# A change to a kernel

A Trainium2 kernel in Tile. Each change is traced through the code before it is run; then its result is given, and at the end why.

## The inputs

From the reference program:

~~~python
D_MODEL = 1024
BATCH = 1
SEQ = 512
DEPTH = 1
PLE_DIM = 256
ML_HEADS = 4
ML_DQK = 128
ML_DV = 256
ML_CONV = 4
ML_CHUNK = 64
SW_Q_HEADS = 16
SW_KV_HEADS = 4
SW_HEAD_DIM = 64
SW_WINDOW = 128
D_FF = 4 * D_MODEL
EPS = 1e-6
ML_QK_W = ML_HEADS * ML_DQK
ML_V_W = ML_HEADS * ML_DV
SW_Q_W = SW_Q_HEADS * SW_HEAD_DIM
SW_KV_W = SW_KV_HEADS * SW_HEAD_DIM
SPLIT_SIZES = (2 * ML_QK_W, ML_V_W, ML_V_W, 2 * ML_HEADS, SW_Q_W, SW_KV_W, SW_KV_W, D_MODEL, D_MODEL)
N_IN = sum(SPLIT_SIZES)
kernel_name = "hybrid_mlstm_swa_sink_parallel_block"
_drawn_inputs = setup_inputs
def setup_inputs(seed: int = 0) -> dict:
    key = jax.random.key(seed)
    ks = jax.random.split(key, 20)
    f32 = jnp.float32
    nrm = lambda k, shape, s: jax.random.normal(k, shape, f32) * s
    gain = lambda k, shape: 1.0 + 0.05 * jax.random.normal(k, shape, f32)
    b_if = jnp.concatenate([
        0.1 * jax.random.normal(ks[3], (DEPTH, ML_HEADS), f32),
        3.0 + 0.5 * jax.random.normal(ks[4], (DEPTH, ML_HEADS), f32),
    ], axis=-1)
    return {
        "x": jax.random.normal(ks[0], (BATCH, SEQ, D_MODEL), f32),
        "p": jax.random.normal(ks[1], (DEPTH, BATCH, SEQ, PLE_DIM), f32),
        "norm_mix_g": gain(ks[2], (DEPTH, D_MODEL)),
        "w_in": nrm(ks[5], (DEPTH, D_MODEL, N_IN), D_MODEL ** -0.5),
        "conv_qk": nrm(ks[6], (DEPTH, ML_CONV, 2 * ML_QK_W), ML_CONV ** -0.5),
        "b_if": b_if,
        "mlstm_norm_g": gain(ks[7], (DEPTH, ML_V_W)),
        "sinks": nrm(ks[8], (DEPTH, SW_Q_HEADS), 0.5),
        "w_branch_a": nrm(ks[9], (DEPTH, ML_V_W, D_MODEL), ML_V_W ** -0.5),
        "w_branch_b": nrm(ks[10], (DEPTH, SW_Q_W, D_MODEL), SW_Q_W ** -0.5),
        "w_out": nrm(ks[11], (DEPTH, D_MODEL, D_MODEL), D_MODEL ** -0.5),
        "norm_mlp_g": gain(ks[12], (DEPTH, D_MODEL)),
        "w_up": nrm(ks[13], (DEPTH, D_MODEL, D_FF), D_MODEL ** -0.5),
        "w_down": nrm(ks[14], (DEPTH, D_FF, D_MODEL), D_FF ** -0.5),
        "norm_ple_g": gain(ks[15], (DEPTH, D_MODEL)),
        "w_ple_gate": nrm(ks[16], (DEPTH, D_MODEL, D_MODEL), D_MODEL ** -0.5),
        "w_ple_proj": nrm(ks[17], (DEPTH, PLE_DIM, D_MODEL), PLE_DIM ** -0.5),
        "final_norm_g": gain(ks[18], (D_MODEL,)),
    }
def setup_inputs(seed=0):
    import zlib
    import numpy as np
    out = dict(_drawn_inputs(seed))
    spreads = {}
    factors = {'mlstm_norm_g': 3.946, 'sinks': 24.968, 'norm_ple_g': 26.211}
    for name, (base, spread) in spreads.items():
        noise = np.random.default_rng([zlib.crc32(name.encode()), seed]).standard_normal(out[name].shape)
        drawn = base * np.exp(spread * noise) if base else spread * noise
        out[name] = __import__('jax').numpy.asarray(drawn.astype(out[name].dtype))
    for name, factor in factors.items():
        out[name] = (out[name] * factor).astype(out[name].dtype)
    return out
~~~

## The kernel

This version passes the check below.

~~~python
from contextlib import ExitStack
import numpy as np
import concourse.bass as bass
import concourse.tile as tile
from concourse import mybir
from concourse._compat import with_exitstack
from concourse.masks import make_identity
F32 = mybir.dt.float32
F32R = mybir.dt.float32r
AF = mybir.ActivationFunctionType
ALU = mybir.AluOpType
AX = mybir.AxisListType
P = 128
S = 512
D = 1024
NT = S // P
KT = D // P
EPS = 1e-6
NEG = -1e30
NH = 4
DV = 256
DFF = 4096
PLE = 256
NACT = 34
WB = 4
WRB = 4
LOOK = 2
LMB = 4
@with_exitstack
def block_kernel(
    ctx: ExitStack,
    tc: tile.TileContext,
    x: bass.AP,
    p: bass.AP,
    w_qkml: bass.AP,
    w_vml: bass.AP,
    w_o: bass.AP,
    w_vsif: bass.AP,
    w_qsw: bass.AP,
    w_ksw: bass.AP,
    w_ga: bass.AP,
    w_gb: bass.AP,
    w_a: bass.AP,
    w_b: bass.AP,
    w_out: bass.AP,
    w_up: bass.AP,
    w_down: bass.AP,
    w_pg: bass.AP,
    w_pp: bass.AP,
    g_mix: bass.AP,
    g_ml: bass.AP,
    g_mlp: bass.AP,
    g_ple: bass.AP,
    g_fin: bass.AP,
    conv: bass.AP,
    b_if: bass.AP,
    sinks: bass.AP,
    out: bass.AP,
):
    nc = tc.nc
    V, A, G, T = nc.vector, nc.scalar, nc.gpsimd, nc.tensor
    def pool(stack, name, **kw):
        return stack.enter_context(tc.tile_pool(name=name, bufs=1, reuse_waits="tile", **kw))
    PSUM = bass.MemoryType.PSUM
    st_s, st_a, st_p = ctx.enter_context(ExitStack()), ctx.enter_context(ExitStack()), ctx.enter_context(ExitStack())
    cp = pool(ctx, "cp")
    wp = pool(ctx, "wp")
    bp = pool(ctx, "bp")
    ap = pool(st_a, "ap")
    c1 = pool(st_s, "c1", side="right")
    sp = pool(st_s, "sp", side="right")
    pp = pool(st_p, "pp", space=PSUM)
    n_names = [0]
    def nm(s):
        n_names[0] += 1
        return f"{s}_{n_names[0]}"
    def ps_g():
        return pp.tile([P, 512], F32, tag="g", bufs=2, name=nm("psg"))
    def ps_t():
        return pp.tile([P, 512], F32, tag="t", bufs=2, name=nm("pst"))
    def ps_a():
        return pp.tile([P, 1024], F32, tag="a", bufs=2, name=nm("psa"))
    def four_a():
        a0, a1 = ps_a(), ps_a()
        return [a0[:, :512], a0[:, 512:], a1[:, :512], a1[:, 512:]]
    def act_f(n="f"):
        return ap.tile([P, 512], F32, tag="act", bufs=NACT, name=nm(n))
    def act_r(n="r"):
        return ap.tile([P, 512], F32R, tag="act", bufs=NACT, name=nm(n))
    def act_hl(n="s"):
        return [act_r(n), act_r(n)]
    def big_hl(n):
        hl = [bp.tile([P, KT, 512], F32R, tag="big", bufs=2, name=nm(n)) for _ in range(2)]
        return hl, [[t[:, k, :] for t in hl] for k in range(KT)]
    def tk(n):
        return sp.tile([P, NH * (DV + 1)], F32, tag="tk", bufs=4, name=nm(n))
    def tok_scratch(n="lm"):
        return sp.tile([P, D], F32, tag="lm", bufs=LMB, name=nm(n))
    def small(n, w, bufs=4):
        return cp.tile([P, w], F32, tag=f"{n}{w}", bufs=bufs, name=nm(n))
    def r32(t):
        return t.bitcast(F32)
    def split(dst, src, scale=None):
        if scale is None:
            done = A.copy(dst[0], src)
            V.tensor_sub(dst[1], src, r32(dst[0]))
            return done.ins
        else:
            A.activation(dst[0], src, AF.Copy, scale=scale)
            V.scalar_tensor_tensor(dst[1], src, scale, r32(dst[0]), ALU.mult, ALU.subtract)
    def load_raw(src, n):
        raw = wp.tile([P, 1024], F32, tag="wr", bufs=WRB, name=nm("wr"))
        nc.sync.dma_start(out=raw[:, :n], in_=src)
        return raw
    def load_w(src, n, dims, raw=None):
        if raw is None:
            raw = load_raw(src, n)
        parts = [wp.tile([P, 1024], F32R, tag=t, bufs=WB, name=nm(t))[:, :n] for t in ("wh", "wl")]
        split(parts, raw[:, :n])
        return [q.rearrange("p (k c) -> p k c", k=dims) for q in parts]
    def pairs(a, b):
        return [(a[0], b[0]), (a[0], b[1]), (a[1], b[0])]
    last_mm = [None]
    def chain(ps, ops, first, last, parts=False):
        for i, (l, r) in enumerate(ops):
            last_mm[0] = T.matmul(ps, l, r, start=first and i == 0, stop=last and i == len(ops) - 1, skip_group_check=parts)
    def quads(src, tags):
        t = []
        for i in range(len(tags)):
            if tags[i] == "wr":
                raw = wp.tile([P, 1024], F32, tag="wr", bufs=WRB, name=nm("wr"))[:, :1024]
            else:
                raw = sp.tile([P, 1024], F32, tag=tags[i], bufs=LMB if tags[i] == "lm" else 2, name=nm("wq"))
            nc.sync.dma_start(out=raw, in_=src[i])
            t.append(raw)
        return t
    def mm_T(ps, w, acts, first=True, last=True):
        ops = []
        for k in range(len(acts)):
            ops += pairs([q[:, k, :] for q in w], acts[k])
        chain(ps, ops, first, last)
    def mm_tok(ps, w, acts, m, first=True, last=True):
        ops = []
        for k in range(len(acts)):
            ops += pairs([q[:, m * P : (m + 1) * P] for q in acts[k]], [q[:, k, :] for q in w])
        chain(ps, ops, first, last)
    nc.scalar.preload_act_table_set("sqrt_and_others")
    ident = cp.tile([P, P], F32, name="ident")
    make_identity(nc, ident)
    ones = cp.tile([P, P], F32, name="ones")
    V.memset(ones, 1.0)
    eps_t = cp.tile([P, 1], F32, name="eps_t")
    V.memset(eps_t, EPS)
    zeros4 = c1.tile([4, P], F32, name="zeros4")
    V.memset(zeros4, 0.0)
    band = c1.tile([P, 2 * P], F32, name="band")
    G.memset(band, 0.0)
    G.affine_select(out=band, in_=band, pattern=[[1, 2 * P]], compare_op=ALU.is_gt, fill=NEG, base=0, channel_multiplier=-1)
    G.affine_select(out=band, in_=band, pattern=[[-1, 2 * P]], compare_op=ALU.is_ge, fill=NEG, base=P, channel_multiplier=1)
    tri = c1.tile([P, P], F32, name="tri")
    G.memset(tri, 0.0)
    G.affine_select(out=tri, in_=tri, pattern=[[1, P]], compare_op=ALU.is_ge, fill=NEG, base=0, channel_multiplier=-1)
    def cols(src, n, name, pool=cp):
        t = pool.tile([P, n], F32, name=name)
        nc.sync.dma_start(out=t, in_=src)
        return t
    xt = [tk("xt")[:, :D] for _ in range(NT)]
    def load_x(m, n=1):
        for c in range(n):
            o = slice(c * D // n, (c + 1) * D // n)
            nc.sync.dma_start(out=xt[m][:, o], in_=x[m * P : (m + 1) * P, o])
    grow = tok_scratch("grow")
    V.memset(grow, 0.0)
    nc.sync.dma_start(out=grow[:1, :], in_=g_mix)
    load_x(0, 2)
    vsif = [(0, 3), (3, 3), (6, 2)]
    wv = [load_raw(w_vsif[0, :, k0 * 264 : (k0 + n) * 264], n * 264) for k0, n in vsif]
    load_x(1)
    load_x(2)
    load_x(3)
    bif = c1.tile([P, 8], F32, name="bif")
    nc.sync.dma_start(out=bif, in_=b_if.broadcast_to([P, 8]))
    idle = ps_a()
    def stir(n):
        for i in range(n):
            tc.keep_in_program_order(T.matmul(idle[:, :P], ones, ones, start=True, stop=True))
    stir(9)
    gmix = ps_a()
    for c in range(2):
        T.matmul(gmix[:, c * 512 : (c + 1) * 512], ones, grow[:, c * 512 : (c + 1) * 512], start=True, stop=True)
    stir(4)
    def rstd_of(ss, n):
        w = ss.shape[1]
        sd = small("sd", w)
        A.activation(sd, ss, AF.Sqrt, bias=eps_t, scale=1.0 / n)
        rs = small("rs", w, 5)
        V.reciprocal(rs, sd)
        return rs
    xns = []
    def norm(m):
        xn = tok_scratch("xn")
        ss = small("ss", 1)
        A.activation(xn, xt[m], AF.Square, accum_out=ss)
        rs = rstd_of(ss, D)
        for c in range(2):
            o = slice(c * 512, (c + 1) * 512)
            V.scalar_tensor_tensor(xn[:, o], xt[m][:, o], rs, gmix[:, o], ALU.mult, ALU.mult)
        xns.append(xn)
    vs = []
    gt = c1.tile([P, NT, 8], F32, name="gt")
    h2, hT = big_hl("h")
    hf = []
    def turn(m):
        wide = ps_a() if m == NT - 1 else None
        for kq in range(2):
            ps = wide[:, kq * 512 : (kq + 1) * 512] if wide is not None else ps_t()
            for k in range(4):
                T.transpose(ps[:, k * P : (k + 1) * P], xns[m][:, kq * 512 + k * P : kq * 512 + (k + 1) * P], ident)
            done = split(
                [t[:, 4 * kq : 4 * kq + 4, m * P : (m + 1) * P] for t in h2],
                ps.rearrange("p (k c) -> p k c", k=4),
            )
        return done
    def values(m):
        ps = ps_g()
        for (k0, n), w in zip(vsif, wv):
            mm_tok(ps[:, :264], w, hT[k0 : k0 + n], m, first=k0 == 0, last=k0 == 6)
        t = sp.tile([P, 256], F32, tag="vs", bufs=4, name=nm("vs"))
        A.copy(t, ps[:, :256])
        vs.append(t)
        return V.tensor_add(gt[:, m, :], ps[:, 256:264], bif)
    norm(0)
    turn(0)
    wv = [load_w(None, n * 264, n, raw) for (_, n), raw in zip(vsif, wv)]
    norm(1)
    values(0)
    norm(2)
    turned = turn(1)
    with tc.issue_after(turned):
        norm(3)
    values(1)
    turn(2)
    turn(3)
    values(2)
    gate_in = values(3)
    def proj_T(wd, i, bank=ps_g):
        ps = bank()
        mm_T(ps, load_w(wd[i], KT * P, KT), hT)
        return ps
    HALF = [slice(0, 64), slice(64, 128)]
    kk, kl = [], []
    for i in range(2):
        ps = proj_T(w_ksw, i, ps_t)
        both = [act_r("kk"), act_r("kk")]
        low = [act_r("kl"), act_r("kl")]
        for ab in range(2):
            s, o = HALF[ab], HALF[1 - ab]
            A.copy(both[ab][s, :], ps[s, :])
            V.tensor_sub(low[ab][s, :], ps[s, :], r32(both[ab][s, :]))
            nc.sync.dma_start(out=r32(both[ab])[o, :], in_=r32(both[ab])[s, :])
            nc.sync.dma_start(out=r32(low[ab])[o, :], in_=r32(low[ab])[s, :])
        kk.append(both)
        kl.append(low)
    gml = cols(g_ml, KT, "gml", c1)
    gmlp = cols(g_mlp, KT, "gmlp")
    gple = cols(g_ple, KT, "gple")
    cw = cols(conv, KT * 4, "cw", c1)
    sink = c1.tile([P, 16], F32, name="sink")
    nc.sync.dma_start(out=sink, in_=sinks.broadcast_to([P, 16]))
    dp = pool(ctx, "dp", space=bass.MemoryType.DRAM)
    god = [dp.tile([P, 2, 512], F32, name=nm("god")) for _ in range(4)]
    obanks = []
    def o_bank(i):
        if i in (0, 1, 6, 7):
            return ps_g()
        if i == 2:
            obanks.extend(four_a())
        return obanks[i - 2]
    def o_proj(i):
        ps = proj_T(w_o, i, lambda: o_bank(i))
        t = act_f("sgo")
        A.activation(t, ps, AF.Sigmoid)
        nc.gpsimd.dma_start(out=god[i // 2][:, i % 2, :], in_=t)
    pgi, pgf = ps_t(), ps_t()
    for m in range(NT):
        T.transpose(pgi[:4, m * P : (m + 1) * P], gt[:, m, :4], ident)
        T.transpose(pgf[:4, m * P : (m + 1) * P], gt[:, m, 4:], ident)
    ig = act_f("ig")[:4, :]
    fg = act_f("fg")[:4, :]
    V.tensor_copy(ig, pgi[:4, :])
    V.tensor_copy(fg, pgf[:4, :])
    lf = act_f("lf")[:4, :]
    V.scalar_tensor_tensor(lf, fg, -1.0, fg, ALU.mult, ALU.max)
    A.activation(lf, lf, AF.Exp, scale=-1.0)
    A.activation(lf, lf, AF.Ln, bias=1.0)
    V.scalar_tensor_tensor(lf, fg, 0.0, lf, ALU.min, ALU.subtract)
    mst = act_f("mst")[:4, :]
    V.tensor_tensor_scan(mst, lf, ig, 0.0, ALU.add, ALU.max)
    fl = act_f("fl")[:4, :]
    for c in range(NT):
        V.tensor_tensor_scan(fl[:, c * P : (c + 1) * P], lf[:, c * P : (c + 1) * P], zeros4, 0.0, ALU.add, ALU.add)
    rr = act_f("rr")[:4, :]
    V.tensor_sub(rr, fl, mst)
    rrd = dp.tile([4, 512], F32, name="rrd")
    nc.gpsimd.dma_start(out=rrd, in_=rr)
    gg = [act_f("gg")[:4, :] for _ in range(NT)]
    for t in range(NT):
        sl = slice(t * P, (t + 1) * P)
        V.tensor_sub(gg[t][:, sl], ig[:, sl], fl[:, sl])
        if t:
            V.tensor_scalar_add(gg[t][:, : t * P], gg[t - 1][:, : t * P], fl[:, t * P - 1 : t * P])
    em = act_f("em")[:4, :]
    A.activation(em, mst, AF.Exp, scale=-1.0)
    o_proj(0)
    o_proj(1)
    def h_part(tok, par):
        o = 0 if tok == 2 else 256
        return [[t[:, 2 * k + par - 1, o : o + 256] for t in h2] for k in range(4)]
    def hf_part(tok, par):
        return [hf[t + (2 if tok == 1 else 0)].rearrange("p (k two) c -> p k two c", two=2)[:, :, par - 1, :] for t in range(2)]
    with tc.issue_after(gate_in.ins):
        for m in range(NT):
            hf.append(tk("hf")[:, :D].rearrange("p (k c) -> p k c", k=KT))
            hi, lo = [r32(t[:, :, m * P : (m + 1) * P]) for t in h2]
            V.tensor_add(hf[m], hi, lo)
    A11, A12, A22 = h_part(1, 1), h_part(1, 2), h_part(2, 2)
    def h_sum(name, a, b, op):
        t = sp.tile([P, 4, 256], F32, tag="pT", bufs=2, name=nm(name))
        halves = [t[:, :, :P], t[:, :, P:]]
        for i in range(2):
            V.tensor_tensor(halves[i], a[i], b[i], op)
        return t, halves
    def h_split(t):
        f = []
        for kh in range(2):
            hl = [q.rearrange("p (k c) -> p k c", k=2) for q in act_hl("hS")]
            split(hl, t[:, 2 * kh : 2 * kh + 2, :])
            f += [[q[:, k, :] for q in hl] for k in range(2)]
        return f
    s1, s1h = h_sum("s1", hf_part(2, 1), hf_part(2, 2), ALU.add)
    s2, s2h = h_sum("s2", s1h, hf_part(1, 1), ALU.subtract)
    S2 = h_split(s2)
    S1 = h_split(s1)
    s4, _ = h_sum("s4", hf_part(1, 2), s2h, ALU.subtract)
    s3, _ = h_sum("s3", hf_part(1, 1), hf_part(2, 1), ALU.subtract)
    S3 = h_split(s3)
    S4 = h_split(s4)
    for i in range(2, 5):
        o_proj(i)
    pgc = ps_t()
    with tc.issue_after(last_mm[0].ins):
        for t in range(NT):
            for s in range(t + 1):
                c = (t * NT + s) * 4
                T.transpose(pgc[:, c : c + 4], gg[t][:, s * P : (s + 1) * P], ident[:4, :4])
            c = (NT * NT + t) * 4
            T.transpose(pgc[:, c : c + 4], em[:, t * P : (t + 1) * P], ident[:4, :4])
    gc = c1.tile([P, NT * NT + NT, 4], F32, name="gc")
    for t in range(NT):
        V.tensor_copy(gc[:, t * NT : t * NT + t + 1, :], pgc[:, t * NT * 4 : (t * NT + t + 1) * 4].rearrange("p (a b) -> p a b", b=4))
    V.tensor_copy(gc[:, NT * NT :, :], pgc[:, NT * NT * 4 : (NT * NT + NT) * 4].rearrange("p (a b) -> p a b", b=4))
    for i in range(5, 8):
        o_proj(i)
    vm = []
    for m in range(NT):
        t = tk("vm").rearrange("p (h d) -> p h d", h=NH)
        G.memset(t[:, :, DV : DV + 1], 1.0)
        vm.append(t)
    def seven(form, prod, X, Y, Z, b, post):
        b11, b12, b21, b22 = b
        n = range(len(b11))
        for i in n:
            prod(X, A11, form(b11[i]), i, True)
        post("p1", X)
        for i in n:
            V.tensor_sub(b12[i], b22[i], b12[i])
            V.tensor_add(b11[i], b12[i], b11[i])
        for i in n:
            prod(X, A12, form(b21[i]), i, False, True)
        post("c11", X)
        for i in n:
            V.tensor_sub(b21[i], b21[i], b11[i])
            prod(Z, S2, form(b11[i]), i, True)
            V.tensor_sub(b11[i], b22[i], b11[i])
        post("t21", Z)
        for i in n:
            prod(Z, S1, form(b11[i]), i, False)
        post("t22", Z)
        for i in n:
            prod(Y, S3, form(b12[i]), i, True)
        post("c22", Y)
        for i in n:
            prod(Z, S4, form(b22[i]), i, False, True)
        post("c12", Z)
        for i in n:
            prod(Y, A22, form(b21[i]), i, False, True)
        post("c21", Y)
    def vml():
        raws = quads(w_vml, ["wr", "wr", "lm", "lm", "wr", "wr", "lm", "lm"])
        a, b = ps_a(), ps_a()
        X, Y, Z = [a[:, :512], a[:, 512:]], [b[:, :512], b[:, 512:]], [ps_g(), ps_g()]
        keep = {}
        def prod(ps, f, w, kh, first, last=False):
            for t in range(2):
                ops = []
                for k in range(2):
                    ops += pairs([h[:, t * P : (t + 1) * P] for h in f[2 * kh + k]], [h[:, k, :] for h in w])
                chain(ps[t], ops, first and kh == 0, last and kh == 1, True)
        def post(what, ps):
            for t in range(2):
                if what[0] == "c":
                    half, nh = int(what[1]), int(what[2]) - 1
                    o = vm[t + (2 if half == 1 else 0)][:, 2 * nh : 2 * nh + 2, :DV]
                    src = ps[t].rearrange("p (h d) -> p h d", h=2)
                if what == "p1":
                    keep["p1", t] = act_f("p1")
                    A.copy(keep["p1", t], ps[t])
                elif what == "c11":
                    A.copy(o, src)
                elif what[0] == "t":
                    keep[what, t] = act_f(what)
                    V.tensor_add(keep[what, t], ps[t], keep["p1", t])
                else:
                    k = keep["p1" if what == "c12" else "t" + what[1:], t]
                    V.tensor_add(o, src, k.rearrange("p (h d) -> p h d", h=2))
        seven(lambda r: load_w(None, 1024, 2, r), prod, X, Y, Z, [raws[2 * i : 2 * i + 2] for i in range(4)], post)
    vml()
    def gate_proj(wd):
        out_d = [None] * 4
        for j in range(2):
            raws = quads(wd[4 * j : 4 * j + 4], ["wr"] * 4 if j == 0 else ["pT"] * 2 + ["wr"] * 2)
            a, b = ps_a(), ps_a()
            two = lambda t: t.rearrange("p (n c) -> p n c", n=2)[:, :, :256]
            X, Y, Z = two(a), two(b), [ps_g()[:, :256], ps_g()[:, :256]]
            keep = {}
            res = [sp.tile([P, 2, 512], F32, tag="lm", bufs=LMB, name=nm("gr")) for _ in range(2)]
            def prod(ps, f, w, _, first, last=False):
                for t in range(2):
                    ops = []
                    for k in range(4):
                        ops += pairs([h[:, k, t * P : (t + 1) * P] for h in w], f[k])
                    chain(ps[:, t, :] if ps is not Z else ps[t], ops, first, last, True)
            def add(o, ps, k):
                if ps is Z:
                    for t in range(2):
                        V.tensor_add(o[:, t, :], ps[t], k[:, t, :])
                else:
                    V.tensor_add(o, ps, k)
            def post(what, ps):
                new = lambda: act_f(what).rearrange("p (n c) -> p n c", n=2)
                if what == "p1":
                    keep["p1"] = new()
                    A.copy(keep["p1"], ps)
                elif what[0] == "t":
                    keep[what] = new()
                    add(keep[what], ps, keep["p1"])
                else:
                    half, nh = int(what[1]), int(what[2]) - 1
                    o = res[nh][:, :, 256:] if half == 1 else res[nh][:, :, :256]
                    if what != "c11":
                        k = keep["p1" if what == "c12" else "t" + what[1:]]
                        add(k, ps, k)
                        ps = k
                    A.activation(o, ps, AF.Sigmoid)
            seven(lambda r: load_w(None, 1024, 4, r), prod, X, Y, Z, [raws[i : i + 1] for i in range(4)], post)
            for nh in range(2):
                d = dp.tile([P, 2, 512], F32, name=nm("gd"))
                nc.gpsimd.dma_start(out=d, in_=res[nh])
                out_d[2 * nh + j] = d
        return out_d
    loaded = {}
    def gate_of(put, i):
        if i % 2 == 0:
            loaded[0] = sp.tile([P, 2, 512], F32, tag="pT", bufs=2, name=nm("gl"))
            nc.sync.dma_start(out=loaded[0], in_=put[i // 2])
        return loaded[0][:, i % 2, :]
    gbd = gate_proj(w_gb)
    gad = gate_proj(w_ga)
    qs = {}
    def q_proj(i):
        ps = proj_T(w_qsw, i)
        for ab in range(2):
            s, o = HALF[ab], HALF[1 - ab]
            t = act_r("qs")
            A.copy(t[s, :], ps[s, :])
            V.tensor_sub(t[o, :], ps[s, :], r32(t[s, :]))
            qs[i, ab] = t
    for i in range(4):
        q_proj(i)
    qk = [None] * 8
    def qk_proj(i):
        ps = proj_T(w_qkml, i)
        acc = act_f("acc")
        A.activation(acc, ps, AF.Copy, scale=cw[:, i * 4 + 3 : i * 4 + 4])
        for s in range(1, 4):
            V.scalar_tensor_tensor(
                acc[:, s:], ps[:, : S - s], cw[:, i * 4 + 3 - s : i * 4 + 4 - s], acc[:, s:], ALU.mult, ALU.add
            )
        qk[i] = acc
    def silu(i):
        sg = act_f("sg")
        A.activation(sg, qk[i], AF.Sigmoid)
        V.scalar_tensor_tensor(qk[i], qk[i], P**-0.5 if i < 4 else 1.0, sg, ALU.mult, ALU.mult)
    yb = [None] * 8
    units = [(kp, n, ab) for kp in range(2) for n in range(NT) for ab in range(2)]
    probs = {}
    def swa_probs(kp, n, ab):
        k0 = max(n - 1, 0) * P
        ls = ps_a()
        for g in range(4):
            q = qs[kp * 4 + g, ab]
            o = ls[:, g * 256 : (g + 1) * 256]
            T.matmul(o, q[:, n * P : (n + 1) * P], kk[kp][ab][:, k0 : k0 + 256], start=True, stop=False)
            T.matmul(o, q[:, n * P : (n + 1) * P], kl[kp][ab][:, k0 : k0 + 256], start=False, stop=True)
        W = P if n == 0 else 2 * P
        kv = 2 * kp + ab
        sk = sink[:, kv * 4 : kv * 4 + 4]
        lm3 = tok_scratch().rearrange("p (g k) -> p g k", g=4)[:, :, :W]
        mx = small("mx", 4)
        for g in range(4):
            V.tensor_tensor_reduce(
                lm3[:, g, :], ls[:, g * 256 : g * 256 + W], band[:, 256 - W :], 0.125, sk[:, g : g + 1], ALU.add, ALU.max, mx[:, g : g + 1]
            )
        nmx = small("nmx", 4)
        V.tensor_scalar_mul(nmx, mx, -1.0)
        ds = small("ds", 4)
        V.tensor_sub(ds, sk, mx)
        es = small("es", 4)
        A.activation(es, ds, AF.Exp)
        sm = small("sm", 4)
        for g in range(4):
            A.activation(lm3[:, g, :], lm3[:, g, :], AF.Exp, bias=nmx[:, g : g + 1], accum_out=sm[:, g : g + 1])
        V.tensor_add(sm, sm, es)
        rc = small("rc", 4)
        V.reciprocal(rc, sm)
        V.tensor_tensor(lm3, lm3, rc.unsqueeze(2).broadcast_to([P, 4, W]), ALU.mult)
        probs[kp, n, ab] = lm3
    def swa_out(kp, n):
        nk = 1 if n == 0 else 2
        lm3 = [probs.pop((kp, n, ab)) for ab in range(2)]
        pTs = []
        for j in range(nk):
            pt = ps_a()
            for ab in range(2):
                for g in range(4):
                    c = ab * 512 + g * P
                    T.transpose(pt[:, c : c + P], lm3[ab][:, g, j * P : (j + 1) * P], ident)
            pT = sp.tile([P, 1024], F32, tag="pT", bufs=2, name=nm("pT"))
            A.copy(pT, pt)
            pTs.append(pT)
        o = ps_t()
        for j in range(nk):
            for ab in range(2):
                c = (2 * kp + ab) * 64
                T.matmul(
                    o[HALF[ab], :],
                    vs[n + 1 - nk + j][:, c : c + 64],
                    pTs[j][:, ab * 512 : (ab + 1) * 512],
                    start=j == 0,
                    stop=j == nk - 1,
                )
        for g in range(4):
            if n == 0:
                yb[kp * 4 + g] = act_hl("yb")
            split([t[:, n * P : (n + 1) * P] for t in yb[kp * 4 + g]], o[:, g * P : (g + 1) * P])
    fill = [lambda: qk_proj(0)] + [lambda i=i: q_proj(i) for i in range(4, 8)]
    fill += [lambda i=i: qk_proj(i) for i in (4, 1, 5, 2, 6, 3)]
    for u in range(LOOK):
        swa_probs(*units[u])
    for u in range(16):
        if u % 3 or u < 3:
            fill.pop(0)()
        if u + LOOK < 16:
            swa_probs(*units[u + LOOK])
        if u % 2:
            swa_out(*units[u][:2])
    qk_proj(7)
    for h in range(NH):
        silu(h)
        silu(4 + h)
    hs = [[act_f("hs") for _ in range(2)] for _ in range(NH)]
    hd = c1.tile([P, NH, NT], F32, name="hd")
    hss = c1.tile([P, NH, NT], F32, name="hss")
    wts = {}
    def h_of(h, t):
        return hs[h][t // 2][:, (t % 2) * DV : (t % 2 + 1) * DV]
    def ml_weights(h):
        pr = sp.tile([P, 512], F32, tag="pr", bufs=2, name=nm("pr"))
        nc.sync.dma_start(out=pr, in_=rrd[h : h + 1, :].broadcast_to([P, 512]))
        dg = act_f("dg")
        V.tensor_tensor(
            dg.rearrange("p (t j) -> p t j", t=NT),
            pr.rearrange("p (t j) -> p t j", t=NT),
            tri.unsqueeze(1).broadcast_to([P, NT, P]),
            ALU.add,
        )
        wT = []
        for s in range(NT):
            dm = act_f("dm")
            n0 = s * P
            for t in range(s, NT):
                src = dg if t == s else pr
                A.activation(
                    dm[:, t * P : (t + 1) * P],
                    src[:, t * P : (t + 1) * P],
                    AF.Exp,
                    bias=gc[:, t * NT + s, h : h + 1],
                )
            psc = ps_t()
            T.matmul(psc[:, n0:], qk[4 + h][:, n0 : n0 + P], qk[h][:, n0:], start=True, stop=True)
            V.tensor_mul(dm[:, n0:], psc[:, n0:], dm[:, n0:])
            wT.append(dm)
        wts[h] = wT
    def ml_out(h):
        wT = wts.pop(h)
        for t in range(NT):
            pn = ps_t()
            for s in range(t + 1):
                T.matmul(
                    pn[:, : DV + 1], wT[s][:, t * P : (t + 1) * P], vm[s][:, h, :], start=s == 0, stop=s == t
                )
            A.copy(h_of(h, t), pn[:, :DV])
            V.tensor_copy(hd[:, h, t : t + 1], pn[:, DV : DV + 1])
        den = small("den", NT, 2)
        V.scalar_tensor_tensor(den, hd[:, h, :], -1.0, hd[:, h, :], ALU.mult, ALU.max)
        V.tensor_max(den, den, gc[:, NT * NT :, h])
        rd = small("rd", NT, 3)
        V.reciprocal(rd, den)
        jk = act_f("jk")
        for t in range(NT):
            A.activation(jk[:, :DV], h_of(h, t), AF.Square, scale=rd[:, t : t + 1], accum_out=hss[:, h, t : t + 1])
        return rd
    def ml_norm(heads, rds):
        n = len(heads) * NT
        rs = rstd_of(hss[:, heads[0] : heads[-1] + 1, :].rearrange("p h t -> p (h t)"), DV)
        for j, h in enumerate(heads):
            V.tensor_mul(rs[:, j * NT : (j + 1) * NT], rs[:, j * NT : (j + 1) * NT], rds[j])
            for t in range(NT):
                V.tensor_scalar_mul(h_of(h, t), h_of(h, t), rs[:, j * NT + t : j * NT + t + 1])
    t2 = [None] * 8
    def branch_b(i):
        ps = ps_g()
        mm_T(ps, load_w(w_b[i], KT * P, KT), yb)
        t2[i] = act_f("gb")
        V.tensor_mul(t2[i], ps, gate_of(gbd, i))
    _, ya = big_hl("ya")
    def ya_of(h):
        for i in (2 * h, 2 * h + 1):
            sg = act_f("sy")
            pt = ps_t()
            for t in range(NT):
                T.transpose(pt[:, t * P : (t + 1) * P], h_of(h, t)[:, (i % 2) * P : (i % 2 + 1) * P], ident)
            V.scalar_tensor_tensor(sg, pt, gml[:, i : i + 1], gate_of(god, i), ALU.mult, ALU.mult)
            split(ya[i], sg)
    ml_weights(0)
    rds = []
    for h in range(NH):
        branch_b(2 * h)
        if h + 1 < NH:
            ml_weights(h + 1)
        rds.append(ml_out(h))
        branch_b(2 * h + 1)
        if h == 1:
            ml_norm([0, 1], rds)
        elif h > 1:
            ml_norm([h], rds[h:])
            ya_of(h - 2)
    ya_of(2)
    ya_of(3)
    mg = []
    for i in range(8):
        ps = ps_g()
        mm_T(ps, load_w(w_a[i], KT * P, KT), ya)
        sg = act_f("sga")
        V.tensor_mul(sg, ps, gate_of(gad, i))
        G.tensor_tensor(sg, sg, t2[i], ALU.add)
        m_ = act_hl("mg")
        split(m_, sg)
        mg.append(m_)
    st_s.close()
    st_p.close()
    xp = pool(ctx, "xp", side="right")
    pp = pool(ctx, "pq", space=PSUM)
    XK = xp.tile([P, NT, D], F32, name="xk")
    xk = [XK[:, m, :] for m in range(NT)]
    for m in range(NT):
        nc.sync.dma_start(out=xk[m], in_=x[m * P : (m + 1) * P, :])
    def pair():
        return pp.tile([P, 2, 512], F32, tag="pair", bufs=3, name=nm("psp"))
    def ps_g():
        return pp.tile([P, 512], F32, tag="g", bufs=2, name=nm("psg"))
    def columns_of(dst, k, g):
        ps = pair()[:, 0, :]
        for m in range(NT):
            T.transpose(ps[:, m * P : (m + 1) * P], xk[m][:, k * P : (k + 1) * P], ident)
        split(dst[k], ps, g[:, k : k + 1])
    x1b, x1 = big_hl("x1")
    for nh in range(2):
        if nh == 0:
            a, b = pair(), pair()
            pv = [a[:, 0, :], a[:, 1, :], b[:, 0, :], b[:, 1, :]]
        else:
            a = pair()
            pv = [a[:, 0, :], a[:, 1, :], ps_g(), ps_g()]
        for c in range(4):
            w = load_w(w_out[nh * 4 + c], 2 * 512, 2)
            for m in range(NT):
                mm_tok(pv[m], w, mg[2 * c : 2 * c + 2], m, first=c == 0, last=c == 3)
        for m in range(NT):
            o = xk[m][:, nh * 512 : (nh + 1) * 512]
            V.tensor_add(o, pv[m], o)
        for k in range(4):
            columns_of(x1, 4 * nh + k, gmlp)
    st_a.close()
    st_m, st_n = ExitStack(), ExitStack()
    np_ = pool(st_n, "np")
    mp = pool(st_m, "mp")
    F = lambda: mp.tile([P, 8, 256], F32, tag="F", bufs=1, name=nm("F"))
    A21, A11, A22, A12, S1, S2, S3, S4 = range(8)
    rB = mp.tile([P, 512], F32, name="rB")
    p1 = np_.tile([P, 2, 512], F32, name="p1")
    psr = pair()[:, 0, :]
    for m in range(NT):
        junk = np_.tile([P, 7 * 256], F32, tag="uf", bufs=8, name=nm("junk"))[:, :D]
        ss = small("ss", 1)
        A.activation(junk, xk[m], AF.Square, accum_out=ss)
        dg = mp.tile([P, 512], F32, tag="rt", bufs=3, name=nm("dg"))[:, :P]
        V.tensor_scalar_mul(dg, ident, rstd_of(ss, D))
        T.matmul(psr[:, m * P : (m + 1) * P], ones, dg, start=True, stop=True)
    A.copy(rB, psr)
    def load_down(q):
        raws = []
        for c in range(8):
            if c < 6:
                t = np_.tile([P, 1024], F32, tag="wd", bufs=6, name=nm("wd"))
            else:
                t = wp.tile([P, 1024], F32, tag="wr", bufs=WRB, name=nm("wr"))[:, :1024]
            nc.sync.dma_start(out=t, in_=w_down[q * 8 + c])
            raws.append(t)
        return raws
    def up(q, uf):
        fs = None
        for f in range(8):
            ps = ps_g()
            mm_T(ps, load_w(w_up[q * 8 + f], KT * P, KT), x1)
            a = mp.tile([P, 512], F32, tag="rt", bufs=3, name=nm("rt"))
            V.scalar_tensor_tensor(a, ps, 0.0, rB, ALU.max, ALU.mult)
            if f % 2 == 0:
                fs = F()
            o = 2 * (f % 2)
            A.activation(fs[:, o : o + 2, :].rearrange("p a b -> p (a b)"), a, AF.Square)
            if f % 2:
                hl = [np_.tile([P, 7 * 256], F32R, tag="uf", bufs=8, name=nm("uf")) for _ in range(2)]
                cut = 3 * 256 if f == 7 else 0
                if cut:
                    split([t[:, :cut] for t in hl], fs[:, 1:4, :].rearrange("p a b -> p (a b)"))
                V.tensor_add(fs[:, S1, :], fs[:, A21, :], fs[:, A22, :])
                V.tensor_sub(fs[:, S3, :], fs[:, A11, :], fs[:, A21, :])
                V.tensor_sub(fs[:, S2, :], fs[:, S1, :], fs[:, A11, :])
                V.tensor_sub(fs[:, S4, :], fs[:, A12, :], fs[:, S2, :])
                split([t[:, cut:] for t in hl], fs[:, 1 + cut // 256 :, :].rearrange("p a b -> p (a b)"))
                uf.append(hl)
    def down(q, uf):
        raws = load_down(q)
        b11, b12, b21, b22 = [[raws[4 * kh + i] for kh in range(2)] for i in range(4)]
        X, Y, Z = pair(), pair(), pair()
        def form(raw):
            return load_w(None, 1024, 2, raw)
        def prod(ps, a, w, kh, first, last):
            for t in range(2):
                o = (a - 1) * 256 + t * P
                ops = []
                for k in range(2):
                    ops += pairs([h[:, o : o + P] for h in uf[2 * kh + k]], [h[:, k, :] for h in w])
                chain(ps[:, t, :], ops, first and kh == 0, last and kh == 1, True)
        def acc(ps, toks, n):
            o = XK[:, 2 * toks : 2 * toks + 2, n * 512 : (n + 1) * 512]
            return V.tensor_add(o, ps, o)
        def acc_p1(toks, n):
            if q == 3:
                tc.keep_in_program_order(acc(p1, toks, n))
        for kh in range(2):
            V.tensor_sub(b12[kh], b22[kh], b12[kh])
        for kh in range(2):
            w = form(b11[kh])
            prod(X, A11, w, kh, True, False)
            V.tensor_add(b11[kh], b12[kh], b11[kh])
            w = form(b11[kh])
            prod(Y, S2, w, kh, True, False)
        if q == 0:
            A.copy(p1, X)
        else:
            V.tensor_add(p1, X, p1)
        acc(Y, 1, 1)
        for kh in range(2):
            w = form(b21[kh])
            prod(X, A12, w, kh, False, True)
            V.tensor_sub(b21[kh], b21[kh], b11[kh])
        acc(X, 1, 0)
        for kh in range(2):
            prod(Y, S3, form(b12[kh]), kh, False, False)
        acc(Y, 0, 1)
        acc_p1(0, 1)
        for kh in range(2):
            V.tensor_sub(b11[kh], b22[kh], b11[kh])
            prod(Z, S1, form(b11[kh]), kh, True, False)
        acc(Z, 0, 1)
        acc_p1(1, 1)
        acc_p1(0, 0)
        for kh in range(2):
            prod(Y, A22, form(b21[kh]), kh, False, True)
        acc(Y, 0, 0)
        for kh in range(2):
            prod(Z, S4, form(b22[kh]), kh, False, True)
        acc(Z, 1, 1)
    def ple_rows():
        ep = pool(st_n, "ep")
        pT = [[ep.tile([P, 512], F32R, name=nm("pT")) for _ in range(2)] for _ in range(2)]
        for m in range(NT):
            t = ep.tile([P, PLE], F32, tag="ptok", bufs=4, name=nm("ptok"))
            nc.sync.dma_start(out=t, in_=p[m * P : (m + 1) * P, :])
            ps = ps_g()
            for k in range(2):
                T.transpose(ps[:, k * P : (k + 1) * P], t[:, k * P : (k + 1) * P], ident)
            for k in range(2):
                split([q[:, m * P : (m + 1) * P] for q in pT[k]], ps[:, k * P : (k + 1) * P])
        return pT
    for q in range(4):
        uf = []
        up(q, uf)
        if q == 3:
            st_m.close()
            pT = ple_rows()
        down(q, uf)
    wp0 = load_w(w_pp[0], 2 * 512, 2)
    st_n.close()
    tp = pool(ctx, "tp")
    pe = [tp.tile([P, D], F32, name=nm("pe")) for _ in range(NT)]
    gfin = tp.tile([P, D], F32, name="gfin")
    nc.sync.dma_start(out=gfin, in_=g_fin.broadcast_to([P, D]))
    V.tensor_scalar_mul(gfin, gfin, -(D**0.5) / 8192)
    def ple(nh, w):
        for m in range(NT):
            ps = ps_g()
            mm_tok(ps, w, pT, m)
            evicted = A.copy(pe[m][:, nh * 512 : (nh + 1) * 512], ps)
        return evicted.ins
    x2b, x2 = big_hl("x2")
    for k in range(4):
        columns_of(x2, k, gple)
    ple(0, wp0)
    for k in range(4, 8):
        columns_of(x2, k, gple)
    evicted = ple(1, load_w(w_pp[1], 2 * 512, 2))
    rk = []
    fs = cp.tile([P, NT, 4], F32, name="fs")
    with tc.issue_after(evicted):
        for m in range(NT):
            junk = tp.tile([P, D], F32, tag="junk", bufs=1, name=nm("junk"))
            ss = small("ss", 1)
            A.activation(junk, xk[m], AF.Square, accum_out=ss)
            rk.append(rstd_of(ss, D))
    def tmp(n):
        return tp.tile([P, 512], F32, tag="tmp", bufs=8, name=nm(n))
    def gate(m, c, n, ps):
        sg = tmp("sgp")
        A.activation(sg[:, :n], ps, AF.Sigmoid, scale=rk[m])
        if (m, c) == (NT - 1, D - 256):
            nc.scalar.preload_act_table_set("sqrt_and_others")
        pr = tmp("prod")[:, :n]
        V.tensor_mul(pr, sg[:, :n], pe[m][:, c : c + n])
        part = xk[m][:, c : c + n]
        if m < NT - 1:
            V.tensor_add(part, part, pr)
        else:
            V.scalar_tensor_tensor(part, part, -1.0, pr, ALU.mult, ALU.subtract)
        if c < D - 256:
            A.activation(sg[:, :n], part, AF.Square, accum_out=fs[:, m, c // 256 : c // 256 + 1])
        return part
    def one(n):
        return tp.tile([P, 1], F32, tag=n, bufs=4, name=nm(n))
    def inv_sqrt(ss):
        bits, y, t = one("bits"), one("iy"), one("it")
        I = mybir.dt.int32
        V.tensor_scalar(bits.bitcast(I), ss.bitcast(I), 1, None, ALU.logical_shift_right)
        V.tensor_scalar(y.bitcast(I), bits.bitcast(I), -1.0, float(0x5F3759DF), ALU.mult, ALU.add)
        for three in (3.0, 12.0, 768.0):
            V.tensor_scalar(t, y, y, ss, ALU.mult, ALU.mult)
            V.tensor_scalar(y, t, three, y, ALU.subtract, ALU.mult)
        return y
    def final(m, s, part):
        ss = one("fss")
        V.tensor_tensor_reduce(tmp("sq")[:, :256], part, part, 1.0, s, ALU.mult, ALU.add, ss)
        if m < NT - 1:
            rs = inv_sqrt(ss)
        else:
            sd, rs = one("fsd"), one("frs")
            A.activation(sd, ss, AF.Sqrt, scale=2.0**-26)
            V.reciprocal(rs, sd)
        o = xk[m][:, 512:]
        if m < NT - 1:
            A.activation(zs[m], zs[m], AF.Copy, scale=rs)
            nc.sync.dma_start(out=out[m * P : (m + 1) * P, :512], in_=zs[m])
            V.scalar_tensor_tensor(o, o, rs, gfin[:, 512:], ALU.mult, ALU.mult)
            nc.sync.dma_start(out=out[m * P : (m + 1) * P, 512:], in_=o)
        else:
            V.scalar_tensor_tensor(o, o, rs, gfin[:, 512:], ALU.mult, ALU.mult)
            nc.sync.dma_start(out=out[m * P : (m + 1) * P, 512:], in_=o)
            A.activation(zs[m], zs[m], AF.Copy, scale=rs)
            nc.scalar.dma_start(out=out[m * P : (m + 1) * P, :512], in_=zs[m])
    a, b = pair(), pair()
    pv = [a[:, 0, :], a[:, 1, :], b[:, 0, :], b[:, 1, :]]
    for c in range(4):
        w = load_w(w_pg[c], 2 * 512, 2)
        for m in range(NT):
            mm_tok(pv[m], w, x2[2 * c : 2 * c + 2], m, first=c == 0, last=c == 3)
    zs = []
    for m in range(NT):
        gate(m, 0, 512, pv[m])
        zs.append(tp.tile([P, 512], F32, name=nm("z")))
        V.tensor_mul(zs[m], xk[m][:, :512], gfin[:, :512])
    wg = [load_w(w_pg[4 + c], 2 * 512, 2) for c in range(4)]
    for m in range(NT):
        for o in (0, 256):
            ps = ps_g()[:, :256]
            for c in range(4):
                mm_tok(ps, [q[:, :, o : o + 256] for q in wg[c]], x2[2 * c : 2 * c + 2], m, first=c == 0, last=c == 3)
            part = gate(m, 512 + o, 256, ps)
            if o == 0:
                s = one("fse")
                V.tensor_scalar(s, fs[:, m, :1], fs[:, m, 2:3], D * EPS, ALU.add, ALU.add)
        final(m, s, part)
_ORDER = [
    "x", "p", "w_qkml", "w_vml", "w_o", "w_vsif", "w_qsw", "w_ksw", "w_ga", "w_gb", "w_a", "w_b", "w_out",
    "w_up", "w_down", "w_pg", "w_pp", "g_mix", "g_ml", "g_mlp", "g_ple", "g_fin", "conv", "b_if", "sinks",
]
def _t_form(w, kt=KT):
    k, n = w.shape
    c = k // (kt * P)
    return w.reshape(c, kt, P, n // P, P).transpose(3, 0, 2, 1, 4).reshape(n // P * c, P, kt * P)
def _tok_form(w, kt, width):
    k, n = w.shape
    c = k // (kt * P)
    return w.reshape(c, kt, P, n // width, width).transpose(3, 0, 2, 1, 4).reshape(n // width * c, P, kt * width)
def _halves(w):
    return w.reshape(4, 2, P, 2, 2, 256).transpose(4, 1, 3, 2, 0, 5).reshape(8, P, 1024)
def _quarters(w):
    return w.reshape(2, 2, 2, P, 2, 512).transpose(0, 2, 4, 3, 1, 5).reshape(8, P, 1024)
def _heads(w):
    k = w.shape[0]
    return w.reshape(k, 2, 2, 4, 64).transpose(0, 1, 3, 2, 4).reshape(k, 1024)
def _columns(g):
    return g.reshape(-1, P).T
def _layout(i):
    w = i["w_in"][0]
    down = i["w_down"][0]
    return {
        "x": i["x"][0],
        "p": i["p"][0, 0],
        "w_qkml": _t_form(w[:, 0:1024]),
        "w_vml": _quarters(w[:, 1024:2048]).reshape(2, 4, P, 1024).transpose(1, 0, 2, 3).reshape(8, P, 1024),
        "w_o": _t_form(w[:, 2048:3072]),
        "w_vsif": _tok_form(np.concatenate([w[:, 4360:4616], w[:, 3072:3080]], axis=1), 8, 264),
        "w_qsw": _t_form(_heads(w[:, 3080:4104])),
        "w_ksw": _t_form(w[:, 4104:4360]),
        "w_ga": _halves(w[:, 4616:5640]),
        "w_gb": _halves(w[:, 5640:6664]),
        "w_a": _t_form(i["w_branch_a"][0]),
        "w_b": _t_form(_heads(i["w_branch_b"][0].T).T),
        "w_out": _tok_form(i["w_out"][0], 2, 512),
        "w_up": _t_form(i["w_up"][0]),
        "w_down": np.concatenate([_quarters(down[q * 1024 : (q + 1) * 1024]) for q in range(4)], axis=0),
        "w_pg": _tok_form(i["w_ple_gate"][0], 2, 512),
        "w_pp": _tok_form(i["w_ple_proj"][0], 2, 512),
        "g_mix": i["norm_mix_g"],
        "g_ml": _columns(i["mlstm_norm_g"][0]),
        "g_mlp": _columns(i["norm_mlp_g"][0]),
        "g_ple": _columns(i["norm_ple_g"][0]),
        "g_fin": i["final_norm_g"][None, :],
        "conv": i["conv_qk"][0].reshape(4, KT, P).transpose(2, 1, 0).reshape(P, KT * 4),
        "b_if": i["b_if"],
        "sinks": i["sinks"],
    }
def kernel(**inputs):
    import concourse.bacc as _bacc
    from concourse.bass_utils import run_bass_kernel_spmd as _run
    given = {k: np.asarray(v) for k, v in inputs.items()}
    nc = _bacc.Bacc("TRN2", target_bir_lowering=False, num_devices=1)
    laid = _layout(given)
    arrays, args = {}, []
    for name in _ORDER:
        a = np.ascontiguousarray(laid[name])
        arrays[f"in_{name}"] = a
        args.append(nc.dram_tensor(f"in_{name}", a.shape, mybir.dt.from_np(a.dtype), kind="ExternalInput").ap())
    args.append(nc.dram_tensor("out_0", (S, D), F32, kind="ExternalOutput").ap())
    with tile.TileContext(nc) as tc:
        block_kernel(tc, *args)
    r = _run(nc, [arrays], core_ids=[0])
    return r.results[0]["out_0"].reshape(1, S, D)
~~~

## The check

Each version is built for the chip and then run in the instruction-level simulator with its race detector on. The run must end, and the outputs must be finite and agree with the reference within bounds. A version can fail by a data race, a semaphore race, a deadlock, NaN or inf, wrong values, a read of memory that it has not written, or a refusal by the build. The simulator fills memory that was never written with NaN and refuses most reads of bytes that still belong to an earlier tile. Tile gives a tile its slot at its first write; tiles of one tag take their slots in the order in which the code first writes them, while other ready work may be reordered; a deadlock over slots is found when the kernel is built.

## Change 1, to the kernel above

~~~diff
--- before.py
+++ after.py
@@ -21,11 +21,12 @@
 DV = 256
 DFF = 4096
 PLE = 256
-NACT = 34
+NACT = 36
 WB = 4
 WRB = 4
 LOOK = 2
 LMB = 4
+LMW = 1088
 @with_exitstack
 def block_kernel(
     ctx: ExitStack,
@@ -93,9 +94,12 @@
         hl = [bp.tile([P, KT, 512], F32R, tag="big", bufs=2, name=nm(n)) for _ in range(2)]
         return hl, [[t[:, k, :] for t in hl] for k in range(KT)]
     def tk(n):
-        return sp.tile([P, NH * (DV + 1)], F32, tag="tk", bufs=4, name=nm(n))
+        return sp.tile([P, NH * (DV + 2)], F32, tag="tk", bufs=4, name=nm(n))
     def tok_scratch(n="lm"):
-        return sp.tile([P, D], F32, tag="lm", bufs=LMB, name=nm(n))
+        return sp.tile([P, LMW], F32, tag="lm", bufs=LMB, name=nm(n))[:, :D]
+    def head_values():
+        t = sp.tile([P, LMW], F32R, tag="lm", bufs=LMB, name=nm("vh"))[:, : NT * (DV + 2)]
+        return t.rearrange("p (s d) -> p s d", s=NT)
     def small(n, w, bufs=4):
         return cp.tile([P, w], F32, tag=f"{n}{w}", bufs=bufs, name=nm(n))
     def r32(t):
@@ -130,7 +134,7 @@
             if tags[i] == "wr":
                 raw = wp.tile([P, 1024], F32, tag="wr", bufs=WRB, name=nm("wr"))[:, :1024]
             else:
-                raw = sp.tile([P, 1024], F32, tag=tags[i], bufs=LMB if tags[i] == "lm" else 2, name=nm("wq"))
+                raw = tok_scratch("wq") if tags[i] == "lm" else sp.tile([P, 1024], F32, tag=tags[i], bufs=2, name=nm("wq"))
             nc.sync.dma_start(out=raw, in_=src[i])
             t.append(raw)
         return t
@@ -364,7 +368,7 @@
     vm = []
     for m in range(NT):
         t = tk("vm").rearrange("p (h d) -> p h d", h=NH)
-        G.memset(t[:, :, DV : DV + 1], 1.0)
+        G.memset(t[:, :, DV:], 1.0)
         vm.append(t)
     def seven(form, prod, X, Y, Z, b, post):
         b11, b12, b21, b22 = b
@@ -433,7 +437,7 @@
             two = lambda t: t.rearrange("p (n c) -> p n c", n=2)[:, :, :256]
             X, Y, Z = two(a), two(b), [ps_g()[:, :256], ps_g()[:, :256]]
             keep = {}
-            res = [sp.tile([P, 2, 512], F32, tag="lm", bufs=LMB, name=nm("gr")) for _ in range(2)]
+            res = [tok_scratch("gr").rearrange("p (n c) -> p n c", n=2) for _ in range(2)]
             def prod(ps, f, w, _, first, last=False):
                 for t in range(2):
                     ops = []
@@ -594,8 +598,17 @@
             tri.unsqueeze(1).broadcast_to([P, NT, P]),
             ALU.add,
         )
-        wT = []
+        if h < 2:
+            room = bp.tile([P, KT, 512], F32R, tag="big", bufs=2, name=nm("wT"))
+            w0, w1, l0, l1 = [room[:, k, :] for k in range(4)]
+            w2 = [room[:, 4, : 2 * P], room[:, 4, 2 * P :]]
+        else:
+            w0, w1, l0, l1 = [act_r("wT") for _ in range(4)]
+            w2 = [sp.tile([P, 2 * P], F32R, tag="vs", bufs=4, name=nm("wT")) for _ in range(2)]
+        wT = [(w0, l0), (w1[:, : 3 * P], l1[:, : 3 * P]), w2, (w1[:, 3 * P :], l1[:, 3 * P :])]
+        vhl = [head_values() for _ in range(2)]
         for s in range(NT):
+            split([v[:, s, :] for v in vhl], vm[s][:, h, :])
             dm = act_f("dm")
             n0 = s * P
             for t in range(s, NT):
@@ -609,16 +622,16 @@
             psc = ps_t()
             T.matmul(psc[:, n0:], qk[4 + h][:, n0 : n0 + P], qk[h][:, n0:], start=True, stop=True)
             V.tensor_mul(dm[:, n0:], psc[:, n0:], dm[:, n0:])
-            wT.append(dm)
-        wts[h] = wT
+            split(wT[s], dm[:, n0:])
+        wts[h] = wT, vhl
     def ml_out(h):
-        wT = wts.pop(h)
+        wT, vhl = wts.pop(h)
         for t in range(NT):
             pn = ps_t()
+            ops = []
             for s in range(t + 1):
-                T.matmul(
-                    pn[:, : DV + 1], wT[s][:, t * P : (t + 1) * P], vm[s][:, h, :], start=s == 0, stop=s == t
-                )
+                ops += pairs([w[:, (t - s) * P : (t - s + 1) * P] for w in wT[s]], [v[:, s, :] for v in vhl])
+            chain(pn[:, : DV + 2], ops, True, True)
             A.copy(h_of(h, t), pn[:, :DV])
             V.tensor_copy(hd[:, h, t : t + 1], pn[:, DV : DV + 1])
         den = small("den", NT, 2)
@@ -643,8 +656,10 @@
         mm_T(ps, load_w(w_b[i], KT * P, KT), yb)
         t2[i] = act_f("gb")
         V.tensor_mul(t2[i], ps, gate_of(gbd, i))
-    _, ya = big_hl("ya")
+    ya = []
     def ya_of(h):
+        if not ya:
+            ya.extend(big_hl("ya")[1])
         for i in (2 * h, 2 * h + 1):
             sg = act_f("sy")
             pt = ps_t()
~~~

### Trace

1. Hunks in order.
- `NACT` 34→36: tag `act`, two more 2048 B slots. New `LMW = 1088`.
- `tk` widens from 1028 to 1032 columns. Tag `lm` tiles become `[P, 1088]`, viewed `[:, :D]`. New `head_values`: F32R, tag `lm`, viewed `[P, 4, 258]`.
- `quads`: `lm` raws come from `tok_scratch`.
- `vm`: the memset covers columns 256 and 257 of each head.
- `gate_proj`: `res` comes from `tok_scratch`.
- `ml_weights`: hi/lo `wT` in tag `big` (h<2) or tags `act` and `vs` (h≥2); two `vhl` in `lm`; a split of `vm` per s.
- `dm` is split into `wT[s]` and no longer kept.
- `ml_out`: one F32R chain into `pn[:, :258]`, tag `t`.
- `ya` is allocated at the first `ya_of`.

2. Does SBUF still fit while `ap` and `sp` are open? Bytes per partition, small tiles padded to 32 B:
- `wp` 12×4096 = 49152; `bp` 32768; `ap` 36×2048 = 73728.
- `sp`: `tk` 4×4128 = 16512, `lm` 4×4352 = 17408, `vs` 4096, `pT` 8192, `pr` 4096; sum 50304.
- `c1`: 512+1024+512+32+128+32+128+64+320+64+64 = 2880.
- `cp`: `ident` and `ones` 1024; `eps_t`, `gmlp`, `gple` 96; `fs` 64; `sd` 3×128; `rs` 3×160; `ss` 128; six width-4 softmax tags 768; `den` 64; `rd` 96; sum 3104.
- Total 211936.
The Trainium skill, "SBUF — State Buffer", gives 224 KiB less 16 KiB of descriptor scratch, about 208 KiB = 212992 B. The margin is about 1,000 B. The body of `make_identity` is not printed. On the printed lines it fits.

3. Views of the wider tiles. `xt` and `hf` take `[:, :D]` of 1032 columns. `vm` becomes `[P, 4, 258]`: `post` writes `:DV` of all four heads for all four m (c11, c12, c21, c22), and `G.memset(t[:, :, DV:], 1.0)` writes 256:258. So the read `vm[s][:, h, :]` touches only written columns. The `lm` views stop at 1024 or 1032, and columns up to 1088 are never addressed.

4. `wT` shapes against `dm[:, n0:]`. s=0: 512 columns into `(w0, l0)`. s=1: 384 into `w1[:, :384]`. s=2: 256 into `w2`. s=3: 128 into `w1[:, 384:]`. `dm[:, n0:]` is written by the Exp loop over t=s..3 and the `tensor_mul`. In `ml_out` the read is block t−s: t=0 reads `wT[0]` block 0; t=2 reads blocks 2, 1, 0 of s=0, 1, 2; t=3 reads blocks 3, 2, 1, 0 of widths 512, 384, 256, 128. Every block is in range and equals the old `wT[s][:, t*P:(t+1)*P]`, since `dm` column `n0 + (t−s)P` is `tP`. Rows 5–7 of `room` stay unwritten and unread.

5. The new chain. `chain(pn[:, :258], ops, True, True)` issues 3, 6, 9, 12 matmuls for t=0..3, with `start` on the first only. The output is 258 fp32 = 1032 B, inside one 2 KiB bank, one group per `pn` tile. Both operands are F32R SBUF tiles written by `A.copy` and `V.tensor_sub`. `v[:, s, :]` starts at 0, 1032, 2064, 3096 B, all multiples of 4, which meets the element-alignment rule. About further width rules for float32r operands the Trainium skill does not say. Column 256 has hi 1.0 and lo 0, so hi·hi + hi·lo + lo·hi gives the sum of weights that `hd` reads. Only lo·lo is dropped, a second-order term.

6. Tag `big`, 2 slots. `h2` holds both until its last reader, `qk_proj(7)`, which precedes `ml_weights(0)`. `room` for h=0 and h=1 take them. Can `ya` get a slot? Its first writes are in `ya_of(0)` at h=2, after `ml_out(0)` and `ml_out(1)`, the last readers of the rooms. The write order room0, room1, ya hi, ya lo has each release earlier in the code. `ya.extend(big_hl("ya")[1])` fills the list before `split(ya[i], sg)`.

7. Tags `lm` and `vs`, 4 slots each. The last `probs` are freed by the final `swa_out`. `vhl(0)` and `vhl(1)` fill `lm`; `vhl(2)` needs `ml_out(0)` and `vhl(3)` needs `ml_out(1)`, each ahead of it in the loop. The four `vs` value tiles are last read in `swa_out`. `w2` for h=2 and h=3 makes four tiles of 1024 B, exactly the slots.

8. Tag `act`: is 36 enough? Live counts in code order:
- Start: `qk` 8 + `yb` 16 = 24.
- After `ml_weights(0)`: 22. `branch_b(0)`: 23. After `ml_weights(1)`: 21. `ml_out(0)` adds 2 `hs`, `branch_b(1)` and `(2)` add 2: 25.
- `ml_weights(2)` peaks at 31 (`dg`, `dm`, four `wT`) and ends at 27. `ml_out(1)`, `branch_b(3)`, `branch_b(4)`: 31.
- `ml_weights(3)`: `dg` 32, `dm0` 33, `w0` and `l0` 35, `dm0` freed 34, `dm1` 35, `w1` 36, `l1` 37.
In strict code order `l1` finds no slot.

9. Is that a cycle? The same count on the passing code gives 31 + `dg` + four `dm` = 36 against `NACT = 34`, so step 8 overcounts by two. The two are `qk[3]` and `qk[7]`, whose last readers are the `psc` matmuls: `T.matmul(psc[:, n0:], qk[4 + h]..., qk[h]...)` depends only on `qk` and a slot of tag `t`. With those freed early the old peak is 34, which matches the constant.
In the new code `psc0` is freed by its `tensor_mul`. `psc1` is freed by `V.tensor_mul(dm[:, n0:], psc[:, n0:], dm[:, n0:])` for s=1, which needs only `dm1`, placed at count 35. `psc2` and `psc3` are next in the write order of tag `t` and take the two slots; ready work may be moved ahead. Both `qk` are then released: 36 − 2 = 34, and `l1` makes 35. `dm1` is freed (34), `dm2` makes 35 and splits into `vs` tiles, `dm3` splits into the existing `w1`, `l1`. The cycle does not form.

10. Remaining `act` counts. After `ml_weights(3)`: 16 + 5 + 4 + 8 = 33. `ml_out(2)` adds two `hs` (35), frees four `wT` after its t=3 chain (31), and `jk` is transient. `branch_b(5)` gives 32, `ya_of(0)` at most 34 before freeing `hs[0]`. From there the count stays at or below 34, and `yb` goes after `branch_b(7)`.

11. Ordering and neighbours. No manual semaphore is added or removed. The new ScalarE copies sit between Exp activations; the Trainium skill, "ScalarE: Activation LUTs", states that copy is in every table set. The new splits read only SBUF tiles starting at partition 0, so no PSUM bank gains a second engine. `pn` keeps its two readers, `A.copy` and `V.tensor_copy`, on one tile, which Tile serializes by bank.

12. Weighing. No fault is certain. The riskiest new access is the first write of `l1` in `ml_weights(3)`, at a code-order count of 37 against 36 slots; it is closed by the `psc` matmul line, which frees two `qk` tiles without needing an `act` slot. Next is the SBUF margin of about 1,000 B, which would show as a build refusal, then the 258-wide F32R operand. The forecast is that the version builds, runs to the end and agrees with the reference.

Verdict before the run: it passes the check (chance of passing: 70 in 100).

### Result

The version passed the check. It also gave the right result on a Trainium2 chip.

## Why change 1 passed

A near version deadlocked:

~~~text
DeadlockException: Deadlock detected!
Tile gl_726_4069 (needed by I-4070, InstDMACopy from kernel.py::479) is waiting for a slot of tag 'pT' of pool 'sp' (bufs=2); all of that tag's slots are held by gl_682_3865, gl_718_4023.
[cut]
~~~

From that version to this one:

~~~diff
--- before.py
+++ after.py
@@ -22,5 +22,5 @@
 DFF = 4096
 PLE = 256
-NACT = 34
+NACT = 36
 WB = 4
 WRB = 4
@@ -95,9 +95,9 @@
         return hl, [[t[:, k, :] for t in hl] for k in range(KT)]
     def tk(n):
-        return sp.tile([P, NH * (DV + 1)], F32, tag="tk", bufs=4, name=nm(n))
+        return sp.tile([P, NH * (DV + 2)], F32, tag="tk", bufs=4, name=nm(n))
     def tok_scratch(n="lm"):
         return sp.tile([P, LMW], F32, tag="lm", bufs=LMB, name=nm(n))[:, :D]
     def head_values():
-        t = sp.tile([P, LMW], F32R, tag="lm", bufs=LMB, name=nm("vh"))[:, : NT * (DV + 1)]
+        t = sp.tile([P, LMW], F32R, tag="lm", bufs=LMB, name=nm("vh"))[:, : NT * (DV + 2)]
         return t.rearrange("p (s d) -> p s d", s=NT)
     def small(n, w, bufs=4):
@@ -369,5 +369,5 @@
     for m in range(NT):
         t = tk("vm").rearrange("p (h d) -> p h d", h=NH)
-        G.memset(t[:, :, DV : DV + 1], 1.0)
+        G.memset(t[:, :, DV:], 1.0)
         vm.append(t)
     def seven(form, prod, X, Y, Z, b, post):
@@ -601,8 +601,10 @@
         if h < 2:
             room = bp.tile([P, KT, 512], F32R, tag="big", bufs=2, name=nm("wT"))
-            w0, w1, w2, l0, l1 = [room[:, k, :] for k in range(5)]
+            w0, w1, l0, l1 = [room[:, k, :] for k in range(4)]
+            w2 = [room[:, 4, : 2 * P], room[:, 4, 2 * P :]]
         else:
-            w0, w1, w2, l0, l1 = [act_r("wT") for _ in range(5)]
-        wT = [(w0, l0), (w1[:, : 3 * P], l1[:, : 3 * P]), (w2[:, : 2 * P], w2[:, 2 * P :]), (w1[:, 3 * P :], l1[:, 3 * P :])]
+            w0, w1, l0, l1 = [act_r("wT") for _ in range(4)]
+            w2 = [sp.tile([P, 2 * P], F32R, tag="vs", bufs=4, name=nm("wT")) for _ in range(2)]
+        wT = [(w0, l0), (w1[:, : 3 * P], l1[:, : 3 * P]), w2, (w1[:, 3 * P :], l1[:, 3 * P :])]
         vhl = [head_values() for _ in range(2)]
         for s in range(NT):
@@ -630,5 +632,5 @@
             for s in range(t + 1):
                 ops += pairs([w[:, (t - s) * P : (t - s + 1) * P] for w in wT[s]], [v[:, s, :] for v in vhl])
-            chain(pn[:, : DV + 1], ops, True, True)
+            chain(pn[:, : DV + 2], ops, True, True)
             A.copy(h_of(h, t), pn[:, :DV])
             V.tensor_copy(hd[:, h, t : t + 1], pn[:, DV : DV + 1])
~~~

The tightest place is tag `act` in `ml_weights(3)`. It is entered with 31 live tiles: `yb` 16, `t2` 5, `qk` 2, `hs` 4, `wT` of h=2 4. The rule comes from the check: tiles of one tag are first written in code order, each needs a free slot, and other ready work may move. `dg`, `dm0`, `w0`, `l0` make 35, `dm0` is freed after `l0`, and `dm1`, `w1` reach 36; `l1` fits only once the remaining `psc` matmuls, which need no `act` slot, release `qk[3]` and `qk[7]`.

The near version has `NACT = 34` and five `act_r("wT")` for each of heads 2 and 3, so it enters with 32; `dg` and `dm0` fill 34. `psc2` waits for `psc0` (freed by its `tensor_mul`), but `psc3` waits for `psc1`, whose `tensor_mul` needs `dm1`, written behind `w0`. So `qk` stays held, `dm0` is freed only by `l0`, and `w0` gets no slot. `NACT = 36` and `w2` moved to tag `vs` remove that cycle.

The message names tag `pT`, not `act`, and is cut. It is a downstream wait. The `nm` calls between the three names, 36 and 8, make the holders the loads of `branch_b(4)` and `ya_of(0)`, and the waiting tile that of `branch_b(6)`. The first is freed only by the `V.tensor_mul(t2[i], ps, gate_of(gbd, i))` of `branch_b(5)` and the second by the `V.scalar_tensor_tensor(sg, ...)` of `ya_of(0)`; both write an `act` tile that comes after the stuck `wT`. The kernel before the change has those same lines; there `dm` itself served as `wT`. Each hunk alone: not run.

The trace in hindsight. The forecast was right. Steps 8 and 9 decided it: the code-order count of 37 against 36 slots, closed by the `psc` matmuls releasing two `qk` tiles. The pass settles that SBUF fits and that the 258-column F32R operands build; the chip run confirms the values. Step 2 rested on the unprinted `make_identity`, on assumed 32 B padding and on an approximate limit. Step 9 rested on the scheduler moving `psc2` and `psc3` ahead, which the check's text allows and the pass bears out.

To carry over. When a change adds longer-lived tiles to a shared tag, count that tag's live tiles at the fullest loop trip in write order. Accept an early release only if neither the releasing instruction nor anything it still waits for needs a further slot of that tag.
